# Two-layer transformer trunk with mixed attention and squared-ReLU MLPs

A Trainium2 kernel in Tile, and a series of changes to it. Each change is traced through the code, then its result is given.

`mixer0` and `fox` run the steps of an order string: they project the normalised tokens, compute attention pair by pair, and add output projections into `hs` with `out_proj`. Matmul operands are split into a rounded high part and a remainder, and `mm3` accumulates three products in PSUM. Weights arrive by DMA in `raw` tiles (five slots) and are split by the scalar, vector and GpSimd engines into `whl` tiles (three slots). Normalised tokens live in the single-slot tags `xhi` and `xlo`, which the MLP reuses for its F16 tokens and weights. Generated semaphores and slot releases order the engines, and a slot is freed only after the last reader of its tile.

## The inputs

The reference program's inputs, by name, type and shape:

~~~text
x: float32 [1, 512, 1024]
rel_bias: float32 [32, 16]
mix_norm: float32 [2, 1024]
mlp_norm: float32 [2, 1024]
even_w_in: float32 [1, 1024, 2840]
even_w_out: float32 [1, 1024, 1024]
cmp_pos_k: float32 [1, 32, 64]
cmp_pos_v: float32 [1, 32, 64]
cmp_k_w1: float32 [1, 2048, 256]
cmp_k_w2: float32 [1, 256, 64]
cmp_v_w1: float32 [1, 2048, 256]
cmp_v_w2: float32 [1, 256, 64]
odd_w_in: float32 [1, 1024, 3088]
odd_b_forget: float32 [1, 16]
odd_w_out: float32 [1, 1024, 1024]
mlp_w1: float32 [2, 1024, 4096]
mlp_w2: float32 [2, 4096, 1024]
final_norm: float32 [1024]
~~~

## The kernel

This version passes the check below. Parts that the changes do not touch are left out, as marked.

~~~python
from contextlib import ExitStack
import concourse.bass as bass
import concourse.tile as tile
from concourse import mybir
from concourse.masks import make_identity
F32 = mybir.dt.float32
FR = mybir.dt.float32r
I32 = mybir.dt.int32
F16 = mybir.dt.float16
AF = mybir.ActivationFunctionType
ALU = mybir.AluOpType
AX = mybir.AxisListType
P = 128
S = 512
D = 1024
NT = S // P
KD = D // P
FF = 4096
HD = 64
NEG = -1e30
SCALE = HD ** -0.5
RMS_EPS = 1e-5
ROOT_BITS = 0x5F3759DF
RSQRT_BITS = 0x5F3759DF - (1 << 22) - (1 << 31)
SEG = [0, 128, 384, 768]
P_UP = 32768.0
V_UP = 32768.0
PTW = 1280
BANKS = [(0, [(0, 0)]), (512, [(1, 0), (3, 384)]), (1024, [(2, 0)])]
PTOFF = {0: 0, 1: 512, 3: 896, 2: 1024}
BUCKET_START = list(range(16)) + [16, 21, 27, 35, 46, 59, 77, 99, 128, 166, 216, 280, 363, 470]
W_RAW = 1024
MIX0_LOW = "DDDDDDDDDDDDPDPDPDPPPDDDPPPDPDPPPPDDDDDDPDDDDPDPPPPDDDPPDPDD"
FOX_LOW = "DDDPDDDPPPDPDPDDDDPPDPDDDPDPDPDPDD"
MLP_LOW = "DDDD"
MIX0_CMP = "b w1 w0 c1 p1 c0 n0 r h10 h11 n1 r p0 h12 h13 r h00 q0 d0 r a1 h01 h02 r h03 q1 r a0 z"
MIX0_ORDER = "c0 k1 q1 n0 v1 v0 k0 n1 m1 c1 m0 k2 n2 o45:0123 o0:0123 n3 k3 x0 m2 y m3 o17:0123 o6:23 z01 o623:01 z23 o23:23"
FOX_ORDER = "v0 f k0 k1 p0 k2 v1 p1 k3 p2 o01:0123 k4 v2 p3 k5 p4 k6 v3 p5 k7 p6 o23:0123 x1 p7 y o45:0123 z01 o67:01 z23 o67:23"
class Trunk:
    def __init__(self, ctx, tc, I, out):
        self.ctx, self.tc, self.nc, self.I, self.out = ctx, tc, tc.nc, I, out
        self.n = 0
        self.pieces = 0
        self.phase = "D"
        self.wout = {}
        e = ctx.enter_context
        PS = bass.MemoryType.PSUM
        self.const = e(tc.tile_pool(name="const", bufs=1))
        self.sm = e(tc.tile_pool(name="sm", bufs=8))
        self.vh = e(tc.tile_pool(name="vh", bufs=4))
        self.xtp = e(tc.tile_pool(name="xtp", bufs=1))
        self.raw = e(tc.tile_pool(name="raw", bufs=5))
        self.whl = e(tc.tile_pool(name="whl", bufs=3))
        self.ps = e(tc.tile_pool(name="ps", bufs=2, space=PS))
        self.dr = e(tc.tile_pool(name="dr", bufs=1, space=bass.MemoryType.DRAM))
        self.ident = self.const.tile([P, P], F32, name="ident")
        make_identity(self.nc, self.ident)
        self.ones = self.const.tile([P, P], F32, name="ones")
        self.nc.gpsimd.memset(self.ones, 1.0)
    def nm(self, s):
        self.n += 1
        return f"{s}_{self.n}"
    def psum(self, tag):
        return self.ps.tile([P, 512], F32, tag=tag, name=self.nm(tag))
    def split(self, srcs, shape, pool):
        nc = self.nc
        a, b = shape
        n = a * b
        raw = self.raw.tile([P, W_RAW], F32, tag="raw", name=self.nm("raw"))
        rv = raw[:, :n].rearrange("p (a b) -> p a b", a=a)
        for c0, c1, src in srcs:
            self.last_load = nc.sync.dma_start(rv[:, :, c0:c1], src)
        def parts(squares=None):
            hl = (pool or self.whl).tile([P, 2, W_RAW], FR, tag="whl", name=self.nm("whl"))
            nc.scalar.activation(hl[:, 0, :n], raw[:, :n], AF.Copy)
            if squares is not None:
                c, scratch, out = squares
                scratch = scratch[:, :n].rearrange("p (a b) -> p a b", a=a)
                nc.scalar.activation(scratch[:, :, :c], rv[:, :, :c], AF.Square, accum_out=out)
            eng = nc.gpsimd if self.phase[self.pieces % len(self.phase)] == "P" else nc.vector
            self.pieces += 1
            eng.tensor_tensor(hl[:, 1, :n], raw[:, :n], hl[:, 0, :n].bitcast(F32), op=ALU.subtract)
            hv = hl[:, :, :n].rearrange("p t (a b) -> p t a b", a=a)
            return [(hv[:, 0, i], hv[:, 1, i]) for i in range(a)]
        return parts
# ... lines 86 to 98 left out
    def cols(self, w, ranges):
        return [pair for call in self.load_cols(w, ranges) for pair in call()]
    def rows(self, w, r0, n, pool=None):
        out = []
        for k in range(n):
            v = w[r0 + k * P:r0 + (k + 1) * P, :].rearrange("(k p) c -> p k c", p=P)
            out += self.split([(0, D, v)], (1, D), pool)()
        return out
    def mm3(self, ps, ahl, bhl, first, last):
        mm = self.nc.tensor.matmul
        mm(ps, ahl[0], bhl[0], start=first, stop=False)
        mm(ps, ahl[0], bhl[1], start=False, stop=False)
        self.mm_last = mm(ps, ahl[1], bhl[0], start=False, stop=last)
    def proj_t(self, ps, w, c0, x, halves=False, part=None):
        for a, b in ([part] if part else [(0, 512)]):
            for k in range(KD):
# ... lines 115 to 117 left out
    def proj_n(self, ps, w, n, x, t):
        for k in range(KD):
            wk = (w[k][0][:, :n], w[k][1][:, :n])
            xk = (x[0][:, k, t * P:(t + 1) * P], x[1][:, k, t * P:(t + 1) * P])
            self.mm3(ps[:, :n], xk, wk, k == 0, k == KD - 1)
    def bcast_row(self, tile_ap, row):
        src = bass.AP(tensor=row.tensor, offset=row.offset, ap=[[0, P], [1, D]])
        self.nc.sync.dma_start(tile_ap, src)
    def inv_rms(self, h, cuts, sq_out):
        nc = self.nc
        st = self.sm.tile([P, 8], F32, tag="nrm", name=self.nm("nrm"))
# ... lines 129 to 149 left out
    def norm(self, h, dst, g):
        y = self.inv_rms(h, (0, D), lambda i: dst)
        for c in (slice(0, D // 2), slice(D // 2, D)):
            self.nc.vector.scalar_tensor_tensor(dst[:, c], h[:, c], y, g[:, c], op0=ALU.mult, op1=ALU.mult)
    def first_tokens(self, xs, small, pos_t, st, row, calls, n, dump, spill, zero):
        nc, tc, pin = self.nc, self.tc, self.tc.keep_in_program_order
        mm_ = nc.tensor.matmul
        xhi = self.xtp.tile([P, KD, S], FR, tag="xhi", name=self.nm("xhi"))
        xlo = self.xtp.tile([P, KD, S], FR, tag="xlo", name=self.nm("xlo"))
# ... lines 159 to 171 left out
        def low(i, eng):
            hl, raw, w, a = made[i]
            pin(eng.tensor_tensor(hl[:, 1, :w], raw[:, :w], hl[:, 0, :w].bitcast(F32), op=ALU.subtract))
        def high(i, cut=0):
            hl = self.whl.tile([P, 2, W_RAW], FR, tag="whl", name=self.nm("whl"))
# ... lines 177 to 182 left out
        def turn(t, j):
            pts[t, j] = self.psum("pt")
            for i in range(4):
                k = 4 * j + i
                pin(nc.tensor.transpose(pts[t, j][:, i * P:(i + 1) * P], xs[t][:, k * P:(k + 1) * P], self.ident))
        part = lambda v, t, k: v[:, k, t * P:(t + 1) * P]
        def turn_hi(t, j):
            for i in range(4):
                k = 4 * j + i
                self.last_hi = pin(nc.scalar.activation(part(xhi, t, k), pts[t, j][:, i * P:(i + 1) * P], AF.Copy, scale=gain[:, k:k + 1]))
# ... lines 193 to 200 left out
        def sq_act(t):
            pin(nc.scalar.activation(dump[0], xs[t], AF.Square, accum_out=ssq[:, t:t + 1]))
        def sq_dve(t):
            pin(nc.vector.tensor_tensor_reduce(dump[1], xs[t], xs[t], 1.0, 0.0, ALU.mult, ALU.add, ssq[:, t:t + 1]))
# ... lines 205 to 251 left out
        for t in range(1, NT):
# ... lines 253 to 269 left out
            if t < NT - 1:
                c = len(terms_t)
                for j, (b, e) in enumerate(((0, c - 15), (c - 15, c - 6))):
                    mm(t, terms_t[b:e])
                    turn(t + 1, j)
# ... lines 275 to 294 left out
    def row_tile(self, row, name):
        g = self.raw.tile([P, W_RAW], F32, tag="raw", name=self.nm(name))[:, :D]
        self.bcast_row(g, row)
        return g
    def norm_t16(self, hs, g, gain, pool, scratch):
        nc = self.nc
        v = nc.vector
        x = self.xtp.tile([P, 2, KD, S], F16, tag="xhi", name=self.nm("x16"))
        ssq = pool.tile([P, NT + 1], F32, name=self.nm("ssq"))
        near, scale, m, y, u = (pool.tile([P, NT], F32, name=self.nm("nr")) for _ in range(5))
        for t in range(NT):
            xn = self.raw.tile([P, W_RAW], F32, tag="raw", name=self.nm("xn"))
            one = lambda a: a[:, t:t + 1]
            for i, c in enumerate((slice(0, D),) if t < NT - 1 else (slice(0, D // 2), slice(D // 2, D))):
                nc.scalar.activation(scratch[:, c], hs[t][:, c], AF.Square, accum_out=ssq[:, t + i:t + i + 1])
            if t == NT - 1:
                v.tensor_tensor(one(ssq), one(ssq), ssq[:, NT:], op=ALU.add)
            nc.gpsimd.tensor_tensor(xn, hs[t], g, op=ALU.mult)
            nc.gpsimd.tensor_scalar(one(near).bitcast(I32), one(ssq).bitcast(I32), -0.5, ROOT_BITS, op0=ALU.mult, op1=ALU.add)
            nc.gpsimd.tensor_tensor(one(scale), one(near), gain, op=ALU.mult)
            nc.scalar.activation(xn, xn, AF.Copy, scale=one(scale))
            for j in range(2):
                pt = self.psum("pt")
                for i in range(4):
                    k = 4 * j + i
                    nc.tensor.transpose(pt[:, i * P:(i + 1) * P], xn[:, k * P:(k + 1) * P], self.ident)
                pv = pt.rearrange("p (k c) -> p k c", k=4)
                dh, dl = (x[:, i, 4 * j:4 * j + 4, t * P:(t + 1) * P] for i in range(2))
                self.x_act = nc.scalar.activation(dh, pv, AF.Copy)
                self.x_dve = v.tensor_tensor(dl, pv, dh, op=ALU.subtract)
        def short():
            v.tensor_scalar(m, ssq[:, :NT], 0.5 / D, 0.5 * RMS_EPS, op0=ALU.mult, op1=ALU.add)
            self.newton(m, y, u)
            v.reciprocal(near, near)
            v.tensor_tensor(y, y, near, op=ALU.mult)
            v.tensor_tensor(y, y, y, op=ALU.mult)
            return y
        return (x[:, 0], x[:, 1]), short
    def scales16(self, squares, out, tag, behind=None):
        nc = self.nc
# ... lines 335 to 339 left out
        def step(after):
            with self.tc.issue_after(after.ins):
                nc.vector.tensor_copy(y, ps[:, :n])
                nc.vector.tensor_scalar(y.bitcast(I32), y.bitcast(I32), 1, None, op0=ALU.logical_shift_right)
                nc.vector.tensor_scalar(y.bitcast(I32), y.bitcast(I32), -1, ROOT_BITS + (15 << 23), op0=ALU.mult, op1=ALU.add)
                nc.vector.reciprocal(out[:, 1], y)
        return step
    def up_load(self, layer, s, pool, tag, tiles, squares, behind=None, scratch=None):
        w = self.I["mlp_w1"][layer]
        raws = [pool.tile([P, W_RAW], F32, tag=tag, name=self.nm("w1")) for _ in range(4)]
        for f, raw in enumerate(raws):
            c = 512 * s + P * f
            self.nc.sync.dma_start(raw.rearrange("p (k c) -> p k c", k=KD), w[:, c:c + P].rearrange("(k p) c -> p k c", p=P))
            with self.tc.issue_after(behind.ins) if behind else ExitStack():
                self.nc.scalar.activation(tiles[f][:, 1] if scratch is None else scratch, raw, AF.Square, accum_out=squares[:, f:f + 1])
        return raws
    def up_split(self, raws, scale, tiles):
        nc = self.nc
        out = []
# ... lines 359 to 364 left out
    def up_tiles(self, s):
        if s % 2:
            return [t[:, j] for t in (self.whl.tile([P, 2, 2, W_RAW], F16, tag="whl", name=self.nm("w16")) for _ in range(2)) for j in range(2)]
        t = self.xtp.tile([P, 4, 2, W_RAW], F16, tag="xlo", name=self.nm("w16"))
        return [t[:, j] for j in range(4)]
    def prepare_mlp(self, layer, behind=None, scratch=None):
        nc = self.nc
        st = self.const.tile([P, 3, 5], F32, name=self.nm("upst"))
        g8 = self.const.tile([P, KD], F32, name=self.nm("g8"))
# ... lines 374 to 378 left out
        def rest(product, after):
            self.scales16(st[:, 0], st[:, 1:], "s", product)(after)
        def part(f):
            self.first_up[0].extend(self.up_split(raws[f:f + 1], st[:, 1:, f:f + 1], tiles[f:f + 1]))
        self.prepare_rest, self.prepare_part = rest, part
    def norm_t(self, hs, g, plain=False):
        nc = self.nc
        xhi = self.xtp.tile([P, KD, S], FR, tag="xhi", name=self.nm("xhi"))
        xlo = self.xtp.tile([P, KD, S], FR, tag="xlo", name=self.nm("xlo"))
        for t in range(NT):
            xn = self.raw.tile([P, W_RAW], F32, tag="raw", name=self.nm("xn"))
# ... lines 390 to 405 left out
    def sub(self, out, ps, hi, scale=None):
        if scale is None:
            self.sub_last = self.nc.vector.tensor_tensor(out, ps, hi.bitcast(F32), op=ALU.subtract)
        else:
            self.nc.vector.scalar_tensor_tensor(out, ps, scale, hi.bitcast(F32), op0=ALU.mult, op1=ALU.subtract)
    def round(self, out, src):
        self.nc.gpsimd.tensor_scalar(out, src, 1.0, 1.0, op0=ALU.mult, op1=ALU.mult)
    def softmax(self, passes, band, gate):
        nc = self.nc
        pt = self.pP.tile([P, PTW], F32, tag="P", name=self.nm("P"))
        st = self.sm.tile([P, 3, 4], F32, tag="sst", name=self.nm("sst"))
# ... lines 417 to 429 left out
    def transpose_p(self, p):
        nc = self.nc
        hi = self.pPT.tile([P, PTW], FR, tag="PTh", name=self.nm("PTh"))
        lo = self.pPT.tile([P, PTW], FR, tag="PTl", name=self.nm("PTl"))
# ... lines 434 to 445 left out
    def softmax_t(self, passes, band):
        nc = self.nc
        pt = self.pP.tile([P, PTW], F32, tag="P", name=self.nm("P"))
        st = self.sm.tile([P, 3, 4], F32, tag="sst", name=self.nm("sst"))
        hl = self.pHL.tile([P, 2, PTW], F16, tag="HL", name=self.nm("HL"))
# ... lines 451 to 478 left out
        t = self.pHT.tile([P, 2 * PTW // P, P], F16, tag="HT", name=self.nm("HT"))
        nc.sync.dma_start_transpose(t, hl.rearrange("p a b -> p (a b)"))
        return t
    def bound_gain(self, g, out):
# ... lines 483 to 486 left out
        v.tensor_scalar(out, out, 0.9 * V_UP / 32, None, op0=ALU.mult)
    def value_scale(self, squares, gain, out):
        nc = self.nc
        n = squares.shape[1]
# ... lines 491 to 499 left out
    def pv(self, po, pt, vs, first, last, after=None):
        def mm(*args, **kw):
            nonlocal after
            i = self.nc.tensor.matmul(*args, **kw)
            if after is not None:
                self.tc.add_manual_dep(i.ins, after.ins.name, mybir.DependencyInfo(
# ... lines 506 to 514 left out
    def pv_pair(self, po, ts, vs, after):
        tv = [t.rearrange("p (a b) c -> p a (b c)", a=2) for t in ts]
        for i, j in enumerate([0, 1, 3, 2]):
            w = S - j * P
            o = PTOFF[j]
            for n, (x, y) in enumerate(((0, 0), (1, 0), (0, 1))):
                for a in range(2):
                    ins = self.nc.tensor.matmul(po[HD * a:HD * a + HD, j * P:], vs[a][j][:, y], tv[a][:, x, o:o + w],
                                                start=i == 0 and n == 0, stop=i == 3 and n == 2)
                    self.pv_last = ins
                    if i == n == a == 0:
                        self.tc.add_manual_dep(ins.ins, after.ins.name, mybir.DependencyInfo(
                            mybir.DependencyClass.Sync, mybir.DependencyReason.DATA), reason="turned by then")
    def split_pair(self, po, scale):
        hl = self.pO.tile([P, 2, S], FR, tag="O", name=self.nm("O"))
        self.nc.scalar.activation(hl[:, 0], po, AF.Copy, scale=scale)
        self.sub(hl[:, 1], po, hl[:, 0], scale)
        return hl
    def combine(self, po, o, lower, scale=None):
        a, b = (slice(0, HD), slice(HD, P)) if lower else (slice(HD, P), slice(0, HD))
        if scale is None:
            self.nc.scalar.activation(o[a], po[b], AF.Copy)
            self.v_last = self.nc.vector.tensor_tensor(o[a], po[a], o[a], op=ALU.add)
# ... lines 538 to 540 left out
    def split_o(self, o):
        hl = self.pO.tile([P, 2, S], FR, tag="O", name=self.nm("O"))
        self.round(hl[:, 0], o)
        self.nc.gpsimd.tensor_tensor(hl[:, 1], o, hl[:, 0].bitcast(F32), op=ALU.subtract)
        return hl
    def out_row(self, w, i, raw, parts, eng):
        nc = self.nc
        raw = raw.tile([P, PTW if raw is self.pP else W_RAW], F32, tag="P" if raw is self.pP else "raw", name=self.nm("raw"))
        nc.sync.dma_start(raw[:, :D], w[P * i:P * i + P, :])
        t = parts.tile([P, 2, W_RAW], FR, tag="whl", name=self.nm("whl"))
        hl = t[:, 0], t[:, 1]
        nc.scalar.activation(hl[0], raw[:, :D], AF.Copy)
        eng.tensor_tensor(hl[1], raw[:, :D], hl[0].bitcast(F32), op=ALU.subtract)
        return hl
    def out_proj(self, w, arg, os, hs, how={}):
        nc = self.nc
        pairs, tiles = ([int(a) for a in part] for part in arg.split(":"))
        for i in pairs:
            if i not in self.wout:
                self.wout[i] = self.out_row(w, i, *how[i]) if i in how else self.rows(w, P * i, 1)[0]
        for t in tiles:
            ps = [self.psum("acc") for _ in range(2)]
            for part in (pairs[:-1], pairs[-1:]) if len(pairs) > 2 and t == tiles[0] else (pairs,):
                for n in range(2):
                    for i in part:
                        o, wc = os[i], self.wout[i]
                        self.mm3(ps[n], (o[:, 0, t * P:(t + 1) * P], o[:, 1, t * P:(t + 1) * P]),
                                 (wc[0][:, n * 512:(n + 1) * 512], wc[1][:, n * 512:(n + 1) * 512]),
                                 i == pairs[0], i == pairs[-1])
            for n in range(2):
                hv = hs[t][:, n * 512:(n + 1) * 512]
                nc.vector.tensor_tensor(hv, ps[n], hv, op=ALU.add)
    def band_setup(self, pool):
        nc, I = self.nc, self.I
        rb = pool.tile([32, 16], F32, tag="rb", name="rb")
        nc.sync.dma_start(rb, I["rel_bias"])
        tb = pool.tile([33, 16], F32, tag="tb", name="tb")
        with self.tc.issue_after(self.after_lo.ins):
            nc.vector.memset(tb, -NEG)
            nc.vector.tensor_scalar(tb[0:32], rb, -1.0, None, op0=ALU.mult)
        eh = pool.tile([33, 640], F32, name="onehot")
        nc.sync.dma_start(eh, I["bucket_onehot"])
        vb = pool.tile([16, 640], F32, name="vb")
        for a, b in ((0, 512), (512, 640)):
            ps = self.psum("s")
            with self.tc.issue_after(self.after_first.ins):
                nc.tensor.matmul(ps[:16, :b - a], tb, eh[:, a:b], start=True, stop=True)
            nc.vector.tensor_copy(vb[:, a:b], ps[:16, :b - a])
        self.bias_dram = [None] * 16
        self.vb = self.dr.tile([16, 640], F32, name="bias_rows")
        nc.sync.dma_start(self.vb, vb)
    def band_rows(self, heads):
        nc, vb = self.nc, self.vb
        for h in heads:
            rep = self.dr.tile([1, P, 640], F32, name=f"bias_dram{h}")
            nc.sync.dma_start(rep, vb[h:h + 1].rearrange("p (o c) -> p o c", o=1).to_broadcast([1, P, 640]))
            self.bias_dram[h] = rep
    def band(self, head, pool=None, tag="band"):
        b = (pool or self.pB).tile([P, S], F32, tag=tag, name=self.nm("band"))
        sc = self.bias_dram[head]
        self.nc.sync.dma_start(b, bass.AP(tensor=sc.tensor, offset=sc.offset + 127, ap=[[639, P], [1, S]]))
        return b
    def stack_q(self, ps, r):
        o = slice(HD, P) if r.start == 0 else slice(0, HD)
        qs = self.pQ.tile([P, S], FR, tag="QS", name=self.nm("QS"))
        self.nc.scalar.activation(qs[r], ps[r], AF.Copy, scale=-SCALE)
        self.sub(qs[o], ps[r], qs[r], -SCALE)
        return qs
    def stack_k(self, ps, r):
        o = slice(HD, P) if r.start == 0 else slice(0, HD)
        ks = self.pK.tile([P, S], FR, tag="KS", name=self.nm("KS"))
# ... lines 612 to 614 left out
    def stack_kl(self, ps, r, ks):
        o = slice(HD, P) if r.start == 0 else slice(0, HD)
        kl = self.pL.tile([P, S], FR, tag="KL", name=self.nm("KL"))
# ... lines 618 to 620 left out
    def flat(self, v):
        return v.rearrange("p a b -> p (a b)" if len(v.shape) == 3 else "p a b c -> p (a b c)")
    def mixer0(self):
# ... lines 624 to 628 left out
        with ExitStack() as cx:
            pool = lambda name, bufs: cx.enter_context(tc.tile_pool(name=name, bufs=bufs))
# ... lines 631 to 637 left out
            vm = [a1.tile([P, 8, 2, HD], FR, tag=f"vm{t}", name=f"vm{t}") for t in range(NT)]
            wview = w.rearrange("(k p) c -> p k c", p=P)
            def load_x(t):
                xt = self.vh.tile([P, D], F32, tag="vh", name=f"x{t}")
                nc.sync.dma_start(xt, I["x"][0, t * P:(t + 1) * P, :])
                xs.append(xt)
            def load_v(k0, k1):
                raw = self.raw.tile([P, W_RAW], F32, tag="raw", name=self.nm("raw"))
# ... lines 646 to 651 left out
            small = self.pP.tile([P, PTW], F32, tag="P", name="small")
            dump = [self.pP.tile([P, PTW], F32, tag="P", name=f"dump{i}")[:, :D] for i in range(2)]
# ... lines 654 to 663 left out
            valid = a1.tile([P, NT], F32, name="valid")
# ... lines 665 to 667 left out
            gates = a1.tile([P, NT, 24], F32, name="gates")
            vn = [a1.tile([P, 4, 2, HD], FR, tag=f"vn{t}", name=f"vn{t}") for t in range(NT)]
            st = a1.tile([P, 7, NT], F32, name="rms")
            row = a1.tile([P, S], F32, name="rmsrow")
            def spill(dst, ps, t):
# ... lines 673 to 675 left out
                self.sub(dst[:, :, 1, :], pv, dst[:, :, 0, :], y)
            def project(wc):
                ps = self.psum("acc")
                self.proj_t(ps, wc, 0, x)
                with self.tc.high_priority(offset=0):
                    nc.vector.tensor_tensor(ps, ps, row, op=ALU.mult)
                return ps
            def values(wc, n, dsts):
                for t in range(NT):
                    ps = self.psum("acc")
                    self.proj_n(ps, wc, n, x, t)
                    with self.tc.high_priority(offset=0):
                        spill(dsts[t], ps, t)
            def spill_first(t, ps):
                spill(vn[t], ps, t)
                nc.scalar.activation(gates[:, t], ps[:, 256:280], AF.Exp, scale=st[:, 4, t:t + 1])
            *x, finish = self.first_tokens(xs, small, a1.tile([P, 32], F32, name="posT"), st, row, calls, 280, dump, spill_first, self.flat(vm[0][:, :4]))
            def nsa_q(g, i):
                c = 1536 + 256 * g + 128 * i
                ps = project(self.cols(w, [(c, c + 128)]))
                with self.tc.high_priority(offset=0):
                    return [self.stack_q(ps, r) for r in (lo, hi)]
# ... lines 698 to 706 left out
            kcc = a1.tile([P, 2, 2, 2, 32], FR, name="kcc")
            vcs = [a1.tile([P, 4, 2, HD], FR, tag=f"vc{g}", name=f"vc{g}") for g in range(2)]
            nk, k, q, cbs = {}, {}, {}, {}
            later = iter([12, 13, 2, 3, 14, 15, 0, 1, 4, 5, 6, 7])
            with tc.tile_pool(name="cmp", bufs=1) as cp:
                blocks, hid, wcmp, rgs = {}, {}, {}, {}
                def cmp_w(c):
                    raw = self.raw.tile([P, W_RAW], F32, tag="raw", name=self.nm("raw"))
                    nc.sync.dma_start(raw.rearrange("p (a b) -> p a b", a=KD), wview[:, :, 2048 + 128 * c:2176 + 128 * c])
                    hi, lo = (self.pPT.tile([P, PTW], FR, tag=t, name=self.nm("wcmp"))[:, :D] for t in ("PTh", "PTl"))
# ... lines 717 to 721 left out
                def cmp_in(c):
# ... lines 723 to 728 left out
                    rg = rgs[c] = cp.tile([P, 8, 2, 32], F32, tag=f"rg{c}", name=self.nm("rg"))
# ... lines 730 to 780 left out
            def nsa_pair(g, i, qs, ptc):
                o = o2.tile([P, S], F32, tag="o", name=self.nm("o"))
                for jj, r in enumerate((lo, hi)):
                    j = 2 * i + jj
                    head = 4 * g + j
# ... lines 786 to 797 left out
            def moba_pair(i, qs, ks, kls):
                o = o2.tile([P, S], F32, tag="o", name=self.nm("o"))
                for j, r in enumerate((lo, hi)):
                    head = 2 * i + j
                    with self.prio():
# ... lines 803 to 809 left out
            def moba_v(c):
                values(self.cols(w, [(1024 + 256 * c, 1280 + 256 * c)]), 256, [v[:, 4 * c:4 * c + 4] for v in vm])
            ck, o = {}, {}
            how = {2: (self.pP, self.whl, nc.vector), 3: (self.pP, self.whl, nc.gpsimd)}
            def step(op, arg):
                if op == "q":
                    q[1] = nsa_q(1, 0) + nsa_q(1, 1)
                elif op == "c":
                    g = int(arg)
                    ck[g] = self.cmp_probs(g, q[g], kcc, gates, valid, b1, cbs.pop(g, None) or self.cmp_bands(g))
                elif op == "v":
                    moba_v(int(arg))
                elif op == "x":
                    self.prepare_mlp(int(arg), self.pv_last)
                elif op == "y":
                    self.prepare_rest(self.pv_last, self.v_last)
                elif op == "z":
                    for f in arg:
                        self.prepare_part(int(f))
                elif op == "k":
                    k[int(arg)] = moba_qk(int(arg))
                elif op == "n":
                    g, i = divmod(int(arg), 2)
                    o[4 + int(arg)] = nsa_pair(g, i, q[g], ck[g])
                elif op == "m":
                    o[int(arg)] = moba_pair(int(arg), *k[int(arg)])
                elif op == "o":
                    self.out_proj(wo, arg, o, hs, how)
            for s in MIX0_ORDER.split():
                step(s[0], s[1:])
        return hs
    def prio(self):
        return self.tc.high_priority(offset=400)
    def compress_blocks(self, rg, c, cp):
        nc, I = self.nc, self.I
        pT = self.pos[c]
        NB = 31
        W = 16 * 2 * NB
        rf = self.pP.tile([P, PTW], F32, tag="P", name=self.nm("rf"))
        rhl = [self.pPT.tile([P, PTW], FR, tag=tg, name=self.nm("rhl")) for tg in ("PTh", "PTl")]
        V = 8 * 4 * NB
# ... lines 851 to 861 left out
        return rhl
    def compress_hidden(self, ps, blocks, c, part):
        w1 = self.I["cmp_k_w1" if c == 0 else "cmp_v_w1"][0]
        mm = self.nc.tensor.matmul
# ... lines 866 to 871 left out
    def compress_act(self, ps, c, cp):
        nc = self.nc
        sg = cp.tile([124, 256], F32, tag="sg", name=self.nm("sg"))
# ... lines 875 to 879 left out
        z, e = (cp.tile([P, 2, 62], F32, tag=t, name=self.nm(t)) for t in ("sz", "se"))
# ... lines 881 to 885 left out
        h = cp.tile([P, 2, 62], F32, tag=f"silu{c}", name=self.nm("silu"))
        nc.vector.tensor_tensor(h, z, e, op=ALU.mult)
        return h
    def compress_out(self, hps, cp, kcc, vcs):
# ... lines 890 to 892 left out
        for c, nm in enumerate(("cmp_k_w2", "cmp_v_w2")):
            t = cp.tile([P, 2, P], F32, tag=f"w2{c}", name=f"w2{c}")
# ... lines 895 to 907 left out
        hr = cp.tile([P, 2, 2, 4, 32], F32, name="hr")
# ... lines 909 to 923 left out
    def cmp_bands(self, g, pool=None):
        nc = self.nc
        cb = self.pP.tile([P, PTW], F32, tag="P", name=self.nm("cb"))[:, :S].rearrange("p (q h n) -> p q h n", q=4, h=4)
# ... lines 927 to 935 left out
    def cmp_probs(self, g, qs, kcc, gates, valid, b1, cb):
# ... lines 937 to 950 left out
        st = b1.tile([P, 2, 16], F32, tag="cst", name=self.nm("cst"))
# ... lines 952 to 966 left out
        th = b1.tile([P, S], FR, tag="ptch", name=self.nm("ptch"))
        tl = b1.tile([P, S], FR, tag="ptcl", name=self.nm("ptcl"))
# ... lines 969 to 971 left out
    def mlp(self, layer, hs, final=None):
# ... lines 973 to 975 left out
        with ExitStack() as cx:
            pool = lambda name, bufs: cx.enter_context(self.tc.tile_pool(name=f"{name}{layer}", bufs=bufs))
            m3 = pool("mlpr", 2)
            ma = pool("mlpa", 3)
            mt = pool("mlpt", 1)
            mg = pool("mlpg", 1)
            mw = pool("mlpw", 4)
            mr = pool("mlpraw", 5)
# ... lines 984 to 986 left out
            up_sq = [mg.tile([P, 4], F32, name=self.nm("upsq")) for _ in range(2)]
            ready = {0: self.first_up}
            loaded = {}
            def load(s, pool, tag, behind):
                tiles = self.up_tiles(s)
                loaded[s] = self.up_load(layer, s, pool, tag, tiles, up_sq[s % 2], behind), tiles
            def up_scale(s, tag, behind=None):
                sc = mg.tile([P, 2, 4], F32, name=self.nm("upsc"))
                return sc, self.scales16(up_sq[s % 2], sc, tag, behind)
            def up_split(s, scale, after):
                raws, tiles = loaded.pop(s)
                sc, step = scale
                step(after)
                ready[s] = self.up_split(raws, sc, tiles), sc
            gain = ready[0][1][:, :, 4:5]
            g = mg.tile([P, D], F32, name=self.nm("g"))
            self.bcast_row(g, I["mlp_norm"][layer])
            scratch = ma.tile([P, 2, 2, S // 2], F32, tag="act", name=self.nm("act"))
            x, short = self.norm_t16(hs, g, gain[:, 0], mg, scratch.rearrange("p a b c -> p (a b c)"))
            after = self.x_act, self.x_dve
            load(1, mr, "w", self.x_act)
            short = short()
            by_token = lambda t: short[:, t:t + 1]
            scale = {}
            def up(s):
                act = [ma.tile([P, 2, 2, S // 2], F32, tag="act", name=self.nm("act")) for _ in range(2)]
                early = {}
                w, undo = ready.pop(s)
                if s == 4 and final is not None:
                    self.bcast_row(g, final)
                if 1 < s < 7:
                    scale[s + 1] = up_scale(s + 1, "acc")
                if s == 0:
                    tags = ("acc", "acc", "s", "s")
                    early = {f: self.psum(tags[f]) for f in range(nf)}
                    for part in ((0, 256), (256, 512)):
                        for f in range(nf):
                            self.proj_t(early[f], w[f], 0, x, part=part)
                            if part[0] and f == 0:
                                up_split(1, up_scale(1, "o", self.mm_last), self.x_dve)
                for f in range(4):
                    if f in early:
                        ps = early[f]
                    else:
                        ps = self.psum("acc")
                        self.proj_t(ps, w[f], 0, x)
                    r = m3.tile([P, S], F32, tag="r", name=self.nm("r"))
                    nc.scalar.activation(r, ps, AF.Relu, scale=undo[:, 1, f:f + 1])
                    rv = r.rearrange("p (l c) -> p l c", l=2)
                    done = nc.scalar.activation(act[f // 2][:, :, f % 2], rv, AF.Square, scale=gain[:, 1])
                    if s == 1 and f == 2:
                        scale[2] = up_scale(2, "o", self.mm_last)
                    if f == (3 if s else 1) and s < 6:
                        load(s + 2, self.raw, "raw", done)
                return act
            def parts(src):
                hl = msp.tile([P, 2, S], FR, tag="sp", name=self.nm("sp"))
# ... lines 1044 to 1046 left out
            def combos(act):
                b = [[self.flat(act[j][:, l]) for l in range(2)] for j in range(2)]
                t1 = mt.tile([P, S], F32, tag="t1", name=self.nm("t1"))
                t2 = mt.tile([P, S], F32, tag="t2", name=self.nm("t2"))
# ... lines 1051 to 1062 left out
            def weights(s):
                q = {}
                for j in (1, 0):
                    for i in range(2):
                        raw = mr.tile([P, W_RAW], F32, tag="w", name=self.nm("w"))
# ... lines 1068 to 1071 left out
                def behind():
                    e = ExitStack()
                    if s == 0:
                        e.enter_context(self.tc.issue_after(after[0].ins))
                        e.enter_context(self.tc.issue_after(after[1].ins))
                    return e
                def hl(src):
                    t = mw.tile([P, 2, W_RAW], FR, tag="whl", name=self.nm("whl"))
# ... lines 1080 to 1083 left out
                def add(out, a_, b_, op):
                    with behind():
                        nc.vector.tensor_tensor(out, a_, b_, op=op)
                s1 = mr.tile([P, W_RAW], F32, tag="w", name=self.nm("w"))
# ... lines 1088 to 1102 left out
            ysum = {}
            def down(s, act):
                bs = combos(act)
                if s < 6:
# ... lines 1107 to 1133 left out
            def finish(t, cuts):
                xn = self.raw.tile([P, W_RAW], F32, tag="raw", name=self.nm("xn"))[:, :D]
                sq = m3.tile([P, S], F32, tag="r", name=self.nm("sq"))
# ... lines 1137 to 1140 left out
                if t < NT - 1:
                    for c in half:
                        nc.gpsimd.tensor_scalar(xn[:, c], xn[:, c], y, 1.0, op0=ALU.mult, op1=ALU.mult)
                        nc.sync.dma_start(self.out[0, t * P:(t + 1) * P, c], xn[:, c])
                else:
                    a, b = slice(0, 448), slice(448, D)
                    nc.scalar.activation(xn[:, a], xn[:, a], AF.Copy, scale=y)
                    nc.vector.tensor_scalar(xn[:, b], xn[:, b], y, None, op0=ALU.mult)
                    nc.scalar.dma_start(self.out[0, t * P:(t + 1) * P, a], xn[:, a])
                    nc.sync.dma_start(self.out[0, t * P:(t + 1) * P, b], xn[:, b])
            def down_plain(s, act):
                b = [[parts(self.flat(act[j][:, l])) for l in range(2)] for j in range(2)]
                wcs = [self.rows(w2, 512 * s + 128 * c, 1, ml if c == 3 else mw) for c in range(4)]
                for t in range(NT):
                    c = P * (t % 2)
                    ends = final is not None and t == NT - 1
                    cuts = (0, 512, 768, 1024) if ends else (0, 512, 1024)
                    for n in range(len(cuts) - 1):
                        sl = slice(cuts[n], cuts[n + 1])
                        ps = self.psum("o" if n == 1 else "s")[:, :cuts[n + 1] - cuts[n]]
                        for i in range(4):
                            k = slice(256 * (i % 2) + c, 256 * (i % 2) + c + P)
                            hl = b[i // 2][t // 2]
                            wc = wcs[i][0]
                            self.mm3(ps, (hl[:, 0, k], hl[:, 1, k]), (wc[0][:, sl], wc[1][:, sl]), i == 0, i == 3)
                        hv = hs[t][:, sl]
                        with self.prio() if ends else ExitStack():
                            nc.vector.scalar_tensor_tensor(hv, ps, by_token(t), hv, op0=ALU.mult, op1=ALU.add)
                    if final is not None:
                        with self.prio() if ends else ExitStack():
                            finish(t, cuts)
# ... lines 1172 to 1176 left out
    def fox(self, hs):
        self.phase, self.pieces = FOX_LOW, 0
        self.wout = {}
        nc, I = self.nc, self.I
        w = I["odd_w_in"][0]
        wo = I["odd_w_out"][0]
        lo, hi = slice(0, HD), slice(HD, P)
        with ExitStack() as cx:
            pool = lambda name, bufs: cx.enter_context(self.tc.tile_pool(name=name, bufs=bufs))
            self.pP = pool("fP", 3)
            self.pHL = pool("fHL", 2)
            self.pHT = pool("fHT", 4)
            last = pool("fW", 1)
            a1 = cx.enter_context(self.tc.tile_pool(name="attf1", bufs=1))
            self.p_up = a1.tile([P, NT], F32, name="pup")
            nc.gpsimd.memset(self.p_up, P_UP)
            vsq = a1.tile([P, 4, 3], F32, name="vsq")
            vscale = a1.tile([P, 4, 2], F32, name="vscale")
            dump = a1.tile([P, W_RAW], F32, name="dump")
            def value_weights(c, ranges):
                calls = self.load_cols(w, ranges)
                return [pair for i, call in enumerate(calls) for pair in call((256, dump, vsq[:, c, i:i + 1]))], len(calls)
            wv = value_weights(0, [(2048, 2304), (3072, 3088)])
            g = self.row_tile(I["mix_norm"][1], "g")
            vgain = a1.tile([P, 1], F32, name="vgain")
            x = self.norm_t(hs, g)
            self.bound_gain(g, vgain)
            zt = a1.tile([P, NT, 16], F32, name="zt")
            band = a1.tile([P, S], F32, name="mband")
# ... lines 1206 to 1208 left out
            fd = self.dr.tile([16, 8, S], F32, name="fox_rows")
            pq = pool("fQ", 3)
            self.pO = pool("fO", 4)
            V = [a1.tile([P, 16, 2, HD], F16, tag=f"v{t}", name=f"v{t}") for t in range(NT)]
            def values(c):
                wc, n = wv if c == 0 else value_weights(c, [(2048 + 256 * c, 2304 + 256 * c)])
                y = vscale[:, c, 0:1]
                for t in range(NT):
                    ps = self.psum("acc")
                    self.proj_n(ps, wc, 272 if c == 0 else 256, x, t)
                    if t == 0:
                        self.value_scale(vsq[:, c, :n], vgain, vscale[:, c])
                    if c == 0:
                        nc.vector.tensor_copy(zt[:, t], ps[:, 256:272])
                    dst = V[t][:, 4 * c:4 * c + 4]
                    with self.tc.high_priority(offset=0):
                        pv = ps[:, :256].rearrange("p (h d) -> p h d", h=4)
                        nc.scalar.activation(dst[:, :, 0, :], pv, AF.Copy, scale=y)
                        nc.vector.scalar_tensor_tensor(dst[:, :, 1, :], pv, y, dst[:, :, 0, :], op0=ALU.mult, op1=ALU.subtract)
            def forget():
                ft = lambda pool_, tag, name, dt: pool_.tile([P, PTW], dt, tag=tag, name=name)
                bf = a1.tile([16, 1], F32, name="bforget")
# ... lines 1231 to 1246 left out
                rows = [a1.tile([16, 2, S], FR, name=f"frow{i}") for i in range(2)]
# ... lines 1248 to 1253 left out
            def qk(i):
# ... lines 1255 to 1261 left out
                for j, r in enumerate((lo, hi)):
                    head = 2 * i + j
                    q1 = pq.tile([P, S], FR, tag="Q1", name=self.nm("Q1"))
                    q2 = pq.tile([68, S], FR, tag="Q2", name=self.nm("Q2"))
                    k1 = pq.tile([P, S], FR, tag="K1", name=self.nm("K1"))
                    k2 = pq.tile([68, S], FR, tag="K2", name=self.nm("K2"))
                    nc.sync.dma_start(q2[64:68].bitcast(F32), fd[head, 0:4])
                    nc.sync.dma_start(k2[64:68].bitcast(F32), fd[head, 4:8])
                    with self.tc.high_priority(offset=0):
                        nc.scalar.activation(q1[lo], psq[r], AF.Copy, scale=-SCALE)
                        self.round(q2[lo], q1[lo].bitcast(F32))
                        self.sub(q1[hi], psq[r], q1[lo], -SCALE)
                        nc.scalar.activation(k1[lo], psk[r], AF.Copy)
                        self.round(k1[hi], k1[lo].bitcast(F32))
                        self.sub(k2[lo], psk[r], k1[lo])
                    st.append((q1, k1, q2, k2))
                return st
            todo = []
            def behind():
                i, ts = todo.pop()
                with self.prio():
                    po = self.psum("o")
                    vs = [[V[t][:, 2 * i + j] for t in range(NT)] for j in range(2)]
                    self.pv_pair(po, ts, vs, self.p_act)
                    o[i] = self.split_pair(po, vscale[:, i // 2, 1:2])
            def pair(i, st):
                ts = []
                for j, (q1, k1, q2, k2) in enumerate(st):
                    with self.prio():
                        ts.append(self.softmax_t([(q1, k1), (q2, k2)], band))
                    if j == 0:
                        self.logits_mid, self.v_mid = self.logits_last, self.v_last
# ... lines 1294 to 1297 left out
            how = {5: (self.pP, last, nc.vector), 6: (self.pP, self.whl, nc.gpsimd), 7: (self.pP, self.whl, nc.gpsimd)}
            def step(op, arg):
                if op == "v":
                    values(int(arg))
                elif op == "f":
                    forget()
                elif op == "x":
                    self.prepare_mlp(int(arg), None, last.tile([P, 2, W_RAW], FR, tag="whl", name="dump2")[:, 0])
                elif op == "y":
                    self.prepare_rest(self.logits_mid, self.v_mid)
                elif op == "z":
                    for f in arg:
                        self.prepare_part(int(f))
                elif op == "k":
                    st[int(arg)] = qk(int(arg))
                elif op == "p":
                    pair(int(arg), st[int(arg)])
                elif op == "o":
                    if int(arg.split(":")[0][-1]) not in o:
                        behind()
                    self.out_proj(wo, arg, o, hs, how)
            for s in FOX_ORDER.split():
                step(s[0], s[1:])
INS = ["x", "rel_bias", "mix_norm", "mlp_norm", "even_w_in", "even_w_out", "cmp_pos_k", "cmp_pos_v",
# ... lines 1322 to 1331 left out
def kernel(**inputs):
# ... lines 1333 to 1337 left out
    for name in INS:
        a = np.ascontiguousarray(inputs[name])
        arrays[f"in_{name}"] = a
        I[name] = nc.dram_tensor(f"in_{name}", a.shape, mybir.dt.from_np(a.dtype), kind="ExternalInput").ap()
    a = bucket_onehot()
    arrays["in_bucket_onehot"] = a
    I["bucket_onehot"] = nc.dram_tensor("in_bucket_onehot", a.shape, F32, kind="ExternalInput").ap()
    out = nc.dram_tensor("out_0", (1, S, D), F32, kind="ExternalOutput").ap()
# ... lines 1346 to 1354 left out
~~~

## The check

Each version is built for the chip and then run in the instruction-level simulator with its race detector on. The run must end, and the outputs must be finite and agree with the reference within bounds. A version can fail by a data race (a PSUM bank conflict among them), a semaphore race, a deadlock, NaN or inf, wrong values, a read of memory that it has not written, or a refusal by the build. The simulator fills memory that was never written with NaN and refuses most reads of bytes that still belong to an earlier tile. Tile gives a tile its slot at its first write; tiles of one tag take their slots in the order in which the code first writes them, while other ready work may be reordered; a deadlock over slots is found when the kernel is built.

## Change 1, to the kernel above

~~~diff
--- before.py
+++ after.py
@@ -34,8 +34,8 @@
 FOX_LOW = "DDDPDDDPPPDPDPDDDDPPDPDDDPDPDPDPDD"
 MLP_LOW = "DDDD"
 MIX0_CMP = "b w1 w0 c1 p1 c0 n0 r h10 h11 n1 r p0 h12 h13 r h00 q0 d0 r a1 h01 h02 r h03 q1 r a0 z"
-MIX0_ORDER = "c0 k1 q1 n0 v1 v0 k0 n1 m1 c1 m0 k2 n2 o45:0123 o0:0123 n3 k3 x0 m2 y m3 o17:0123 o6:23 z01 o623:01 z23 o23:23"
-FOX_ORDER = "v0 f k0 k1 p0 k2 v1 p1 k3 p2 o01:0123 k4 v2 p3 k5 p4 k6 v3 p5 k7 p6 o23:0123 x1 p7 y o45:0123 z01 o67:01 z23 o67:23"
+MIX0_ORDER = "c0 k1 q1 n0 v1 v0 k0 n1 m1 c1 m0 k2 n2 o45:0123 o0:0123 n3 x0 k3 m2 y m3 z0123 o17:012 o623:01 o17:3 o623:23"
+FOX_ORDER = "v0 f k0 k1 p0 k2 v1 p1 k3 p2 o01:0123 k4 v2 p3 k5 p4 k6 v3 p5 k7 p6 o23:0123 x1 p7 y z0123 o45:012 o67:01 o45:3 o67:23"
 class Trunk:
     def __init__(self, ctx, tc, I, out):
         self.ctx, self.tc, self.nc, self.I, self.out = ctx, tc, tc.nc, I, out
@@ -296,7 +296,7 @@
         g = self.raw.tile([P, W_RAW], F32, tag="raw", name=self.nm(name))[:, :D]
         self.bcast_row(g, row)
         return g
-    def norm_t16(self, hs, g, gain, pool, scratch):
+    def norm_t16(self, hs, g, gain, pool):
         nc = self.nc
         v = nc.vector
         x = self.xtp.tile([P, 2, KD, S], F16, tag="xhi", name=self.nm("x16"))
@@ -305,8 +305,9 @@
         for t in range(NT):
             xn = self.raw.tile([P, W_RAW], F32, tag="raw", name=self.nm("xn"))
             one = lambda a: a[:, t:t + 1]
-            for i, c in enumerate((slice(0, D),) if t < NT - 1 else (slice(0, D // 2), slice(D // 2, D))):
-                nc.scalar.activation(scratch[:, c], hs[t][:, c], AF.Square, accum_out=ssq[:, t + i:t + i + 1])
+            for i, c in enumerate((slice(0, KD),) if t < NT - 1 else (slice(0, KD // 2), slice(KD // 2, KD))):
+                nc.scalar.activation(x[:, 1, c, t * P:(t + 1) * P], hs[t].rearrange("p (k c) -> p k c", k=KD)[:, c], AF.Square,
+                                     accum_out=ssq[:, t + i:t + i + 1])
             if t == NT - 1:
                 v.tensor_tensor(one(ssq), one(ssq), ssq[:, NT:], op=ALU.add)
             nc.gpsimd.tensor_tensor(xn, hs[t], g, op=ALU.mult)
@@ -1001,8 +1002,7 @@
             gain = ready[0][1][:, :, 4:5]
             g = mg.tile([P, D], F32, name=self.nm("g"))
             self.bcast_row(g, I["mlp_norm"][layer])
-            scratch = ma.tile([P, 2, 2, S // 2], F32, tag="act", name=self.nm("act"))
-            x, short = self.norm_t16(hs, g, gain[:, 0], mg, scratch.rearrange("p a b c -> p (a b c)"))
+            x, short = self.norm_t16(hs, g, gain[:, 0], mg)
             after = self.x_act, self.x_dve
             load(1, mr, "w", self.x_act)
             short = short()
@@ -1295,7 +1295,7 @@
                         behind()
                 todo.append((i, ts))
             st, o = {}, {}
-            how = {5: (self.pP, last, nc.vector), 6: (self.pP, self.whl, nc.gpsimd), 7: (self.pP, self.whl, nc.gpsimd)}
+            how = {5: (self.pP, self.whl, nc.vector), 6: (self.pP, self.whl, nc.vector), 7: (self.pP, last, nc.vector)}
             def step(op, arg):
                 if op == "v":
                     values(int(arg))
~~~

The change runs `x0` before `k3`, splits and interleaves the last output projections in both order strings, reassigns the pools and engines of rows 5 to 7 in `fox`, and sends `norm_t16`'s squares into `x[:, 1]`. Two things are to be checked: whether the F16 squares in `x[:, 1]` are fully overwritten before being used, and whether the `whl` slots suffice for every row live between `o17:012` and `o17:3`.

For token tile `t`, the squares go to `x[:, 1, c, t * P:(t + 1) * P]`, eight blocks of 128 columns. Later in the same pass `v.tensor_tensor(dl, pv, dh, op=ALU.subtract)` writes the same eight blocks, four per `j`, and the transposes read `xn` and `self.ident`, not `x`. `ssq` comes from the accumulator, which adds fp32 results according to the Trainium skill's page on ScalarE activation tables. The F16 squares are overwritten unread.

`whl` has `bufs=3`. Rows 1 and 7 take two tiles through `rows`, and `o17:3` still reads both. For `o623:01`, row 6 takes the third, read until `o623:23`, and `how[2]` asks `self.whl` for a fourth, for row 2.

So row 2 needs `o17:3` to finish. The `acc` tiles of `o17:3` are first written after the four of `o623:01`, and `acc` has two slots. Token tile 0 gives those slots back only after row 2's products are summed. Row 2 waits for `o17:3`, `o17:3` for `acc`, and `acc` for row 2.

Verdict: it deadlocks.

Result: the version deadlocked.

~~~text
DeadlockException: Deadlock detected!
Tile O_506_3226 (needed by I-3227, InstTensorScalarPtr from kernel.py::413) is waiting for a slot of tag 'O' of pool 'l0O' (bufs=3); all of that tag's slots are held by O_286_2092, O_387_2624, O_459_2997.
Tile whl_549_3440 (needed by I-3441, InstActivation from kernel.py::553) is waiting for a slot of tag 'whl' of pool 'whl' (bufs=3); all of that tag's slots are held by whl_537_3377, whl_539_3382, whl_547_3435.
Tile o_508_3235 (needed by I-3298, InstActivation from kernel.py::537) is waiting for a slot of tag 'o' of pool 'l0o' (bufs=1); all of that tag's slots are held by o_479_3097.
[cut]
~~~

## Change 2, to the kernel above

~~~diff
--- before.py
+++ after.py
@@ -34,8 +34,8 @@
 FOX_LOW = "DDDPDDDPPPDPDPDDDDPPDPDDDPDPDPDPDD"
 MLP_LOW = "DDDD"
 MIX0_CMP = "b w1 w0 c1 p1 c0 n0 r h10 h11 n1 r p0 h12 h13 r h00 q0 d0 r a1 h01 h02 r h03 q1 r a0 z"
-MIX0_ORDER = "c0 k1 q1 n0 v1 v0 k0 n1 m1 c1 m0 k2 n2 o45:0123 o0:0123 n3 k3 x0 m2 y m3 o17:0123 o6:23 z01 o623:01 z23 o23:23"
-FOX_ORDER = "v0 f k0 k1 p0 k2 v1 p1 k3 p2 o01:0123 k4 v2 p3 k5 p4 k6 v3 p5 k7 p6 o23:0123 x1 p7 y o45:0123 z01 o67:01 z23 o67:23"
+MIX0_ORDER = "c0 k1 q1 n0 v1 v0 k0 n1 m1 c1 m0 k2 n2 o45:0123 o0:0123 n3 k3 x0 m2 y m3 z0123 o17:012 o623:01 o17:3 o623:23"
+FOX_ORDER = "v0 f k0 k1 p0 k2 v1 p1 k3 p2 o01:0123 k4 v2 p3 k5 p4 k6 v3 p5 k7 p6 o23:0123 x1 p7 y z0123 o45:012 o67:01 o45:3 o67:23"
 class Trunk:
     def __init__(self, ctx, tc, I, out):
         self.ctx, self.tc, self.nc, self.I, self.out = ctx, tc, tc.nc, I, out
@@ -296,23 +296,25 @@
         g = self.raw.tile([P, W_RAW], F32, tag="raw", name=self.nm(name))[:, :D]
         self.bcast_row(g, row)
         return g
-    def norm_t16(self, hs, g, gain, pool, scratch):
+    def norm_t16(self, hs, g, gain, pool):
         nc = self.nc
         v = nc.vector
         x = self.xtp.tile([P, 2, KD, S], F16, tag="xhi", name=self.nm("x16"))
         ssq = pool.tile([P, NT + 1], F32, name=self.nm("ssq"))
         near, scale, m, y, u = (pool.tile([P, NT], F32, name=self.nm("nr")) for _ in range(5))
+        halves = (slice(0, D // 2), slice(D // 2, D))
         for t in range(NT):
             xn = self.raw.tile([P, W_RAW], F32, tag="raw", name=self.nm("xn"))
             one = lambda a: a[:, t:t + 1]
-            for i, c in enumerate((slice(0, D),) if t < NT - 1 else (slice(0, D // 2), slice(D // 2, D))):
-                nc.scalar.activation(scratch[:, c], hs[t][:, c], AF.Square, accum_out=ssq[:, t + i:t + i + 1])
+            for i, c in enumerate((slice(0, D),) if t < NT - 1 else halves):
+                nc.scalar.activation(xn[:, c], hs[t][:, c], AF.Square, accum_out=ssq[:, t + i:t + i + 1])
             if t == NT - 1:
                 v.tensor_tensor(one(ssq), one(ssq), ssq[:, NT:], op=ALU.add)
-            nc.gpsimd.tensor_tensor(xn, hs[t], g, op=ALU.mult)
-            nc.gpsimd.tensor_scalar(one(near).bitcast(I32), one(ssq).bitcast(I32), -0.5, ROOT_BITS, op0=ALU.mult, op1=ALU.add)
-            nc.gpsimd.tensor_tensor(one(scale), one(near), gain, op=ALU.mult)
-            nc.scalar.activation(xn, xn, AF.Copy, scale=one(scale))
+            v.tensor_scalar(one(near).bitcast(I32), one(ssq).bitcast(I32), 1, None, op0=ALU.logical_shift_right)
+            v.tensor_scalar(one(near).bitcast(I32), one(near).bitcast(I32), -1, ROOT_BITS, op0=ALU.mult, op1=ALU.add)
+            v.tensor_tensor(one(scale), one(near), gain, op=ALU.mult)
+            for c in halves:
+                v.scalar_tensor_tensor(xn[:, c], hs[t][:, c], one(scale), g[:, c], op0=ALU.mult, op1=ALU.mult)
             for j in range(2):
                 pt = self.psum("pt")
                 for i in range(4):
@@ -547,8 +549,11 @@
         nc = self.nc
         raw = raw.tile([P, PTW if raw is self.pP else W_RAW], F32, tag="P" if raw is self.pP else "raw", name=self.nm("raw"))
         nc.sync.dma_start(raw[:, :D], w[P * i:P * i + P, :])
-        t = parts.tile([P, 2, W_RAW], FR, tag="whl", name=self.nm("whl"))
-        hl = t[:, 0], t[:, 1]
+        if parts is self.pPT:
+            hl = [parts.tile([P, PTW], FR, tag=t, name=self.nm(t))[:, :D] for t in ("PTh", "PTl")]
+        else:
+            t = parts.tile([P, 2, W_RAW], FR, tag="whl", name=self.nm("whl"))
+            hl = t[:, 0], t[:, 1]
         nc.scalar.activation(hl[0], raw[:, :D], AF.Copy)
         eng.tensor_tensor(hl[1], raw[:, :D], hl[0].bitcast(F32), op=ALU.subtract)
         return hl
@@ -810,7 +815,9 @@
             def moba_v(c):
                 values(self.cols(w, [(1024 + 256 * c, 1280 + 256 * c)]), 256, [v[:, 4 * c:4 * c + 4] for v in vm])
             ck, o = {}, {}
-            how = {2: (self.pP, self.whl, nc.vector), 3: (self.pP, self.whl, nc.gpsimd)}
+            v, g = nc.vector, nc.gpsimd
+            how = {1: (self.raw, self.whl, v), 7: (self.pP, self.whl, v), 6: (self.pP, self.pPT, g),
+                   2: (self.pP, self.whl, g), 3: (self.pP, self.pPT, g)}
             def step(op, arg):
                 if op == "q":
                     q[1] = nsa_q(1, 0) + nsa_q(1, 1)
@@ -1001,8 +1008,7 @@
             gain = ready[0][1][:, :, 4:5]
             g = mg.tile([P, D], F32, name=self.nm("g"))
             self.bcast_row(g, I["mlp_norm"][layer])
-            scratch = ma.tile([P, 2, 2, S // 2], F32, tag="act", name=self.nm("act"))
-            x, short = self.norm_t16(hs, g, gain[:, 0], mg, scratch.rearrange("p a b c -> p (a b c)"))
+            x, short = self.norm_t16(hs, g, gain[:, 0], mg)
             after = self.x_act, self.x_dve
             load(1, mr, "w", self.x_act)
             short = short()
@@ -1176,7 +1182,6 @@
                 prev = nxt
     def fox(self, hs):
         self.phase, self.pieces = FOX_LOW, 0
-        self.wout = {}
         nc, I = self.nc, self.I
         w = I["odd_w_in"][0]
         wo = I["odd_w_out"][0]
@@ -1295,7 +1300,8 @@
                         behind()
                 todo.append((i, ts))
             st, o = {}, {}
-            how = {5: (self.pP, last, nc.vector), 6: (self.pP, self.whl, nc.gpsimd), 7: (self.pP, self.whl, nc.gpsimd)}
+            self.pPT = None
+            how = {5: (self.pP, self.whl, nc.vector), 6: (self.pP, self.whl, nc.gpsimd), 7: (self.pP, last, nc.gpsimd)}
             def step(op, arg):
                 if op == "v":
                     values(int(arg))
~~~

The change interleaves the last output projections, moves `norm_t16`'s seed and scaling to the vector engine, places `mixer0` rows in `whl`, `PTh` and `PTl`, and drops `fox`'s reset of `self.wout`. Two things are to be checked: whether the row slots suffice for all rows live between `o17:012` and `o17:3`, and whether `self.wout` holds `odd_w_out` rows whenever `fox` calls `out_proj`.

In `mixer0`, `how` sends rows 1, 7 and 2 to `self.whl` and rows 6 and 3 to `PTh` and `PTl`. Three `whl` rows match `bufs=3`, provided that earlier rows have left. Rows 4, 5 and 0 are not in `how`, so `rows` gave each of them a `whl` tile, read by `o45:0123` and `o0:0123`.

`out_proj` loads a row only `if i not in self.wout`, and `fox` no longer assigns `self.wout = {}`. Keys 0, 4 and 5 are still present, so `o01:0123` and `o45:012` in `fox` read the tiles of `mixer0`, not rows of `odd_w_out`. Those reads keep three of three `whl` slots taken after `o0:0123`.

The next `whl` tile that `split` asks for, and row 1 by `how[1]`, get no slot. Without row 1, `o17:012` cannot add to `hs`; `fox` starts from `norm_t(hs, g)`, so its `out_proj` never runs and never frees a slot. The wrong weights are a second fault, met later because slots are settled during the build.

Verdict: it deadlocks.

Result: the version deadlocked.

~~~text
DeadlockException: Deadlock detected!
Tile w16_474_3083 (needed by I-3089, InstActivation from kernel.py::356) is waiting for a slot of tag 'xlo' of pool 'xtp' (bufs=1); all of that tag's slots are held by xlo_5_142.
Tile whl_461_3002 (needed by I-3003, InstActivation from kernel.py::75) is waiting for a slot of tag 'whl' of pool 'whl' (bufs=3); all of that tag's slots are held by whl_389_2629, whl_391_2634, whl_401_2703.
Tile w1_478_3087 (needed by I-3094, InstDMACopy from kernel.py::354) is waiting for a slot of tag 'raw' of pool 'raw' (bufs=5); all of that tag's slots are held by raw_460_3000, raw_465_3037, w1_475_3084, w1_476_3085, w1_477_3086.
[cut]
~~~

## Change 3, to the kernel above

~~~diff
--- before.py
+++ after.py
@@ -35,7 +35,7 @@
 MLP_LOW = "DDDD"
 MIX0_CMP = "b w1 w0 c1 p1 c0 n0 r h10 h11 n1 r p0 h12 h13 r h00 q0 d0 r a1 h01 h02 r h03 q1 r a0 z"
 MIX0_ORDER = "c0 k1 q1 n0 v1 v0 k0 n1 m1 c1 m0 k2 n2 o45:0123 o0:0123 n3 k3 x0 m2 y m3 o17:0123 o6:23 z01 o623:01 z23 o23:23"
-FOX_ORDER = "v0 f k0 k1 p0 k2 v1 p1 k3 p2 o01:0123 k4 v2 p3 k5 p4 k6 v3 p5 k7 p6 o23:0123 x1 p7 y o45:0123 z01 o67:01 z23 o67:23"
+FOX_ORDER = "v0 f k0 k1 p0 k2 v1 p1 k3 p2 o01:0123 k4 v2 p3 k5 p4 k6 v3 p5 k7 p6 o23:0123 x1 p7 y z01 o45:012 z23 o67:01 o45:3 o67:23"
 class Trunk:
     def __init__(self, ctx, tc, I, out):
         self.ctx, self.tc, self.nc, self.I, self.out = ctx, tc, tc.nc, I, out
@@ -296,23 +296,25 @@
         g = self.raw.tile([P, W_RAW], F32, tag="raw", name=self.nm(name))[:, :D]
         self.bcast_row(g, row)
         return g
-    def norm_t16(self, hs, g, gain, pool, scratch):
+    def norm_t16(self, hs, g, gain, pool):
         nc = self.nc
         v = nc.vector
         x = self.xtp.tile([P, 2, KD, S], F16, tag="xhi", name=self.nm("x16"))
         ssq = pool.tile([P, NT + 1], F32, name=self.nm("ssq"))
         near, scale, m, y, u = (pool.tile([P, NT], F32, name=self.nm("nr")) for _ in range(5))
+        halves = (slice(0, D // 2), slice(D // 2, D))
         for t in range(NT):
             xn = self.raw.tile([P, W_RAW], F32, tag="raw", name=self.nm("xn"))
             one = lambda a: a[:, t:t + 1]
-            for i, c in enumerate((slice(0, D),) if t < NT - 1 else (slice(0, D // 2), slice(D // 2, D))):
-                nc.scalar.activation(scratch[:, c], hs[t][:, c], AF.Square, accum_out=ssq[:, t + i:t + i + 1])
+            for i, c in enumerate((slice(0, D),) if t < NT - 1 else halves):
+                nc.scalar.activation(xn[:, c], hs[t][:, c], AF.Square, accum_out=ssq[:, t + i:t + i + 1])
             if t == NT - 1:
                 v.tensor_tensor(one(ssq), one(ssq), ssq[:, NT:], op=ALU.add)
-            nc.gpsimd.tensor_tensor(xn, hs[t], g, op=ALU.mult)
-            nc.gpsimd.tensor_scalar(one(near).bitcast(I32), one(ssq).bitcast(I32), -0.5, ROOT_BITS, op0=ALU.mult, op1=ALU.add)
-            nc.gpsimd.tensor_tensor(one(scale), one(near), gain, op=ALU.mult)
-            nc.scalar.activation(xn, xn, AF.Copy, scale=one(scale))
+            v.tensor_scalar(one(near).bitcast(I32), one(ssq).bitcast(I32), 1, None, op0=ALU.logical_shift_right)
+            v.tensor_scalar(one(near).bitcast(I32), one(near).bitcast(I32), -1, ROOT_BITS, op0=ALU.mult, op1=ALU.add)
+            v.tensor_tensor(one(scale), one(near), gain, op=ALU.mult)
+            for c in halves:
+                v.scalar_tensor_tensor(xn[:, c], hs[t][:, c], one(scale), g[:, c], op0=ALU.mult, op1=ALU.mult)
             for j in range(2):
                 pt = self.psum("pt")
                 for i in range(4):
@@ -1001,8 +1003,7 @@
             gain = ready[0][1][:, :, 4:5]
             g = mg.tile([P, D], F32, name=self.nm("g"))
             self.bcast_row(g, I["mlp_norm"][layer])
-            scratch = ma.tile([P, 2, 2, S // 2], F32, tag="act", name=self.nm("act"))
-            x, short = self.norm_t16(hs, g, gain[:, 0], mg, scratch.rearrange("p a b c -> p (a b c)"))
+            x, short = self.norm_t16(hs, g, gain[:, 0], mg)
             after = self.x_act, self.x_dve
             load(1, mr, "w", self.x_act)
             short = short()
@@ -1295,7 +1296,7 @@
                         behind()
                 todo.append((i, ts))
             st, o = {}, {}
-            how = {5: (self.pP, last, nc.vector), 6: (self.pP, self.whl, nc.gpsimd), 7: (self.pP, self.whl, nc.gpsimd)}
+            how = {5: (self.pP, self.whl, nc.vector), 6: (self.pP, self.whl, nc.vector), 7: (self.pP, last, nc.vector)}
             def step(op, arg):
                 if op == "v":
                     values(int(arg))
~~~

The change interleaves `fox`'s last projections, reassigns the pools and engines of its rows 5 to 7, dumps `norm_t16`'s squares into `xn`, and computes the seed and scaled rows on the vector engine. Two things are to be checked: whether the shifted integer seed in `near` agrees with what `short` later undoes, and whether `whl` and `last` have slots for rows 4 to 7 until `o67:23`.

`one(ssq)` is complete before the seed: one full-width square, or two halves and their sum for the last token tile. The shift acts on raw bits; the multiply by -1 and the add of `ROOT_BITS` run in fp32, which the Trainium skill's VectorE page calls exact only below 2^24. The rounded result is stored in `near`, which scales the row through `scale`, and `short` takes `v.reciprocal(near, near)` of those values, so the seed's error cancels. Both `halves` of `xn` are rewritten from `hs[t]` and `g`, after `scale`, which depends on the squares dumped there.

Row 4 is not in `how` and takes a `whl` tile through `rows`; rows 5 and 6 take the other two of three slots. Row 7 takes the one slot of `last`, which `dump2` leaves after the squares of `x1`. Rows 0 to 3 are last read by `o01:0123` and `o23:0123`. With `o45:3` behind `o67:01`, four `O` tiles are live, and `pool("fO", 4)` holds four.

Verdict: it passes the check.

Result: the version passed the check.

## Change 4, on top of change 3

~~~diff
--- before.py
+++ after.py
@@ -34,8 +34,8 @@
 FOX_LOW = "DDDPDDDPPPDPDPDDDDPPDPDDDPDPDPDPDD"
 MLP_LOW = "DDDD"
 MIX0_CMP = "b w1 w0 c1 p1 c0 n0 r h10 h11 n1 r p0 h12 h13 r h00 q0 d0 r a1 h01 h02 r h03 q1 r a0 z"
-MIX0_ORDER = "c0 k1 q1 n0 v1 v0 k0 n1 m1 c1 m0 k2 n2 o45:0123 o0:0123 n3 k3 x0 m2 y m3 o17:0123 o6:23 z01 o623:01 z23 o23:23"
-FOX_ORDER = "v0 f k0 k1 p0 k2 v1 p1 k3 p2 o01:0123 k4 v2 p3 k5 p4 k6 v3 p5 k7 p6 o23:0123 x1 p7 y z01 o45:012 z23 o67:01 o45:3 o67:23"
+MIX0_ORDER = "c0 k1 q1 n0 v1 v0 k0 n1 m1 c1 m0 k2 n2 o45:0123 o0:0123 n3 x0 k3 m2 y m3 z0123 o17:012 o623:01 o17:3 o623:23"
+FOX_ORDER = "v0 f k0 k1 p0 k2 v1 p1 k3 p2 o01:0123 k4 v2 p3 k5 p4 k6 v3 p5 k7 p6 o23:0123 x1 p7 y z0123 o45:012 o67:01 o45:3 o67:23"
 class Trunk:
     def __init__(self, ctx, tc, I, out):
         self.ctx, self.tc, self.nc, self.I, self.out = ctx, tc, tc.nc, I, out
@@ -549,8 +549,11 @@
         nc = self.nc
         raw = raw.tile([P, PTW if raw is self.pP else W_RAW], F32, tag="P" if raw is self.pP else "raw", name=self.nm("raw"))
         nc.sync.dma_start(raw[:, :D], w[P * i:P * i + P, :])
-        t = parts.tile([P, 2, W_RAW], FR, tag="whl", name=self.nm("whl"))
-        hl = t[:, 0], t[:, 1]
+        if parts is self.pPT:
+            hl = [parts.tile([P, PTW], FR, tag=t, name=self.nm(t))[:, :D] for t in ("PTh", "PTl")]
+        else:
+            t = parts.tile([P, 2, W_RAW], FR, tag="whl", name=self.nm("whl"))
+            hl = t[:, 0], t[:, 1]
         nc.scalar.activation(hl[0], raw[:, :D], AF.Copy)
         eng.tensor_tensor(hl[1], raw[:, :D], hl[0].bitcast(F32), op=ALU.subtract)
         return hl
@@ -812,7 +815,9 @@
             def moba_v(c):
                 values(self.cols(w, [(1024 + 256 * c, 1280 + 256 * c)]), 256, [v[:, 4 * c:4 * c + 4] for v in vm])
             ck, o = {}, {}
-            how = {2: (self.pP, self.whl, nc.vector), 3: (self.pP, self.whl, nc.gpsimd)}
+            v, g = nc.vector, nc.gpsimd
+            how = {1: (self.raw, self.whl, v), 7: (self.pP, self.whl, v), 6: (self.pP, self.pPT, g),
+                   2: (self.pP, self.whl, g), 3: (self.pP, self.pPT, g)}
             def step(op, arg):
                 if op == "q":
                     q[1] = nsa_q(1, 0) + nsa_q(1, 1)
@@ -1177,7 +1182,6 @@
                 prev = nxt
     def fox(self, hs):
         self.phase, self.pieces = FOX_LOW, 0
-        self.wout = {}
         nc, I = self.nc, self.I
         w = I["odd_w_in"][0]
         wo = I["odd_w_out"][0]
@@ -1296,7 +1300,8 @@
                         behind()
                 todo.append((i, ts))
             st, o = {}, {}
-            how = {5: (self.pP, self.whl, nc.vector), 6: (self.pP, self.whl, nc.vector), 7: (self.pP, last, nc.vector)}
+            self.pPT = None
+            how = {5: (self.pP, self.whl, nc.vector), 6: (self.pP, self.whl, nc.gpsimd), 7: (self.pP, last, nc.gpsimd)}
             def step(op, arg):
                 if op == "v":
                     values(int(arg))
~~~

The change moves `x0` before `k3`, interleaves the last projections, spreads `mixer0` rows over `whl`, `PTh` and `PTl`, changes engines for `fox` rows 6 and 7, and drops `fox`'s `self.wout` reset. Two things are to be checked: whether `self.wout` holds `odd_w_out` rows whenever `fox` calls `out_proj`, and whether `k3` finishes reading `xlo` before `prepare_mlp`'s tile takes that slot.

`out_proj` loads a row only `if i not in self.wout`, and `fox` no longer assigns `self.wout = {}`. In `mixer0`, rows 4, 5 and 0 are not in `how`, so `rows` puts each in a `whl` tile. In `fox`, `o01:0123` and `o45:012` find keys 0, 4 and 5 and read those same tiles instead of `odd_w_out` rows. Their last reader now lies in `fox`, and `whl` has `bufs=3`, so after `o0:0123` no slot is left.

`up_tiles(0)` takes tag `xlo` of `xtp`, with `bufs=1`, so its first write waits for the last read of `xlo` by `k3`. Ready work of `k3` may move ahead of `x0`, but its weights come through `split`, which needs a `whl` tile. `k3` therefore stands still, and `xlo` stays held.

`m3` needs `k[3]`, `o623:01` needs `m3`, and `fox` needs the finished `hs` for `norm_t(hs, g)`. Its `out_proj` alone would free `whl`, so the circle closes. The wrong weights are a second fault, but the build stops before any value exists.

Verdict: it deadlocks.

Result: the version deadlocked.

~~~text
DeadlockException: Deadlock detected!
Tile w16_462_3003 (needed by I-3009, InstActivation from kernel.py::356) is waiting for a slot of tag 'xlo' of pool 'xtp' (bufs=1); all of that tag's slots are held by xlo_5_142.
Tile raw_472_3054 (needed by I-3055, InstDMACopy from kernel.py::72) is waiting for a slot of tag 'raw' of pool 'raw' (bufs=5); all of that tag's slots are held by raw_467_3017, w1_463_3004, w1_464_3005, w1_465_3006, w1_466_3007.
Tile whl_468_3019 (needed by I-3020, InstActivation from kernel.py::75) is waiting for a slot of tag 'whl' of pool 'whl' (bufs=3); all of that tag's slots are held by whl_389_2629, whl_391_2634, whl_401_2703.
[cut]
~~~
